# A change to a kernel

A Trainium2 kernel in raw Bass. Each change is traced through the code before it is run; then its result is given, and at the end why.

## The inputs

From the reference program:

~~~python
D_MODEL = 1024
BATCH = 1
SEQ = 512
DEPTH = 2
CTX_LEN = 256
GRID_W = 64
EPS = 1e-6
A_WIDTH = D_MODEL // 4
A_HEADS = 4
A_HEAD_DIM = A_WIDTH // A_HEADS
CHUNK = 128
B_WIDTH = D_MODEL // 2
B_HEADS = 4
B_V_DIM = B_WIDTH // B_HEADS
B_QK_DIM = B_V_DIM // 2
ROPE_AXIS_DIM = B_QK_DIM // 2
ROPE_THETA = 10000.0
Q_BLOCK = 128
C_WIDTH = D_MODEL // 4
C_CONV = 31
MIX_WIDTH = A_WIDTH + B_WIDTH + C_WIDTH
QK_COLS = B_HEADS * 2 * B_QK_DIM
COL_A = 0
COL_Q = COL_A + 2 * A_WIDTH
COL_K = COL_Q + QK_COLS
COL_V = COL_K + QK_COLS
COL_C = COL_V + B_WIDTH
IN_COLS = COL_C + 2 * C_WIDTH
D_FF = ((8 * D_MODEL // 3 + 127) // 128) * 128
FFN_CONV = 3
F32 = jnp.float32
HEAD_DIM = 64
A_HEADS_2 = 8
A_KV_HEADS = 2
A_GROUP = A_HEADS_2 // A_KV_HEADS
B_HEADS_2 = 8
NA_ROWS = 8
NA_COLS = 16
MLA_HEADS = 16
MLA_Q_LORA = 768
MLA_KV_LORA = 256
MLA_NOPE_DIM = 64
MLA_ROPE_DIM = 32
MLA_V_DIM = 64
D_FF_2 = 2816
CONV_WIDTH = 3
N_MOD = 6
DEEPNORM_ALPHA = (2 * DEPTH) ** 0.25
def setup_inputs(seed=0):
    out = dict(first_inputs(seed))
    for name, value in second_inputs(seed + 1).items():
        if name != "x":
            out[name + "_2"] = value
    return out
def setup_inputs(seed=0):
    import zlib
    import numpy as np
    out = dict(_drawn_inputs(seed))
    spreads = {}
    factors = {'ln_v_g': 3.447,
     'ln_v_b': 7.989,
     'b_s': 7.976,
     'q_norm_g': 6.572,
     'k_norm_g': 6.123,
     'subln_g': 2.703,
     'conv_b': 8.0,
     'ln_c_g': 4.355,
     'ln_c_b': 8.0,
     'ffn_conv_b': 5.193,
     'ctx_2': 8.0,
     'c_ctx_2': 4.069,
     'l0_q_gain_2': 8.0,
     'l0_k_gain_2': 8.0,
     'l0_rpb_2': 6.536,
     'l0_ln1_b_2': 2.817,
     'l0_conv_b_2': 8.0,
     'l0_ln2_b_2': 2.819,
     'l1_cq_gain_2': 8.0,
     'l1_ckv_gain_2': 8.0,
     'l1_w_uq_2': 5.805,
     'l1_ln1_b_2': 2.945,
     'l1_conv_b_2': 36.073,
     'l1_ln2_b_2': 2.876}
    for name, (base, spread) in spreads.items():
        noise = np.random.default_rng([zlib.crc32(name.encode()), seed]).standard_normal(out[name].shape)
        drawn = base * np.exp(spread * noise) if base else spread * noise
        out[name] = __import__('jax').numpy.asarray(drawn.astype(out[name].dtype))
    for name, factor in factors.items():
        out[name] = (out[name] * factor).astype(out[name].dtype)
    return out
~~~

## The kernel

This version passes the check below. Parts that the changes do not touch are left out, as marked.

~~~python
import math
from contextlib import ExitStack, contextmanager
import numpy as np
import concourse.bass as bass
from concourse import mybir
ALU = mybir.AluOpType
ACT = mybir.ActivationFunctionType
AX = mybir.AxisListType
F32 = mybir.dt.float32
F32R = mybir.dt.float32r
P = 128
D = 1024
DC = D // P
LAT, CTX = 512, 256
TOK = LAT + CTX
# ... lines 16 to 60 left out
    def __init__(self, name, w, kc, cols, toks, k0=0, m=P, regular=False):
        self.name, self.w, self.kc, self.cols, self.toks, self.k0, self.m = name, w, kc, cols, toks, k0, m
# ... lines 63 to 66 left out
def spans(toks):
    return [(0, LAT), (LAT, CTX)] if toks == TOK else [(0, toks)]
def build(nc, d, out):
# ... lines 70 to 119 left out
    with ctx:
# ... lines 121 to 137 left out
        big = lambda c: BIG[:, c * TOK:(c + 1) * TOK]
# ... lines 139 to 151 left out
        TMP = [place(f"TMP{i}", [P, TOK]) for i in range(3)]
        CST = place("CST", [P, CONST_COLS])
        ONES = place("ONES", [P, P])
# ... lines 155 to 158 left out
        SC = place("SC", [P, DC, 4])
        LAM = place("LAM", [P, 8])
        SM = place("SM", [P, 40])
        assert at[0] <= nc.sbuf_usable_end, (at[0], nc.sbuf_usable_end)
        IDENT, BONES = CST[:, 0:128], CST[:, 128:256]
# ... lines 164 to 167 left out
        MROW0 = [place(f"MROW0{i}", [P, 512], F32, pt0 + i * 2048) for i in range(2)]
# ... lines 169 to 181 left out
        MW = [place(f"MW{i}", [P, DC, 1024], F32, big0 + i * 32768) for i in range(2)]
# ... lines 183 to 198 left out
        PS = [bank(f"PS{i}") for i in range(4)]
        LIN = PS[0:2]
        STAT, AUX = PS[2], PS[3]
        biasd = nc.dram_tensor("bias_rows", (64, 120 * 64), F32, kind="Internal").ap()
        def sem(name):
            return ctx.enter_context(nc.semaphore(name))
        class S:
# ... lines 206 to 218 left out
            dve_step = sem("dve_step")
# ... lines 220 to 231 left out
            mod_ready = sem("mod_ready")
            sq_ready = sem("sq_ready")
            sq_used = sem("sq_used")
# ... lines 235 to 240 stand in the diff
            centered = sem("centered")
            h_mid = sem("h_mid")
            h_hi = sem("h_hi")
# ... lines 244 to 313 left out
            def seen(self, sem, n=1, lag=0):
                self.taken[sem] = self.taken.get(sem, 0) + n
                return self.value(self.taken, sem) - lag if self.taken[sem] > lag else 0
            def one(self, sem, at=None):
                if at is None:
                    self.made[sem] = self.made.get(sem, 0) + 1
                    at = self.value(self.made, sem)
                self.last = (sem, at)
                return 1
# ... lines 323 to 339 left out
        PARAMS = {}
# ... lines 341 to 368 left out
        def par(li, n, c=0, parts=slice(0, P)):
            part, r = PARAMS[li][0][n]
# ... lines 371 to 388 left out
        def tiles(w, x, body, per, tail=None):
            n, first = x.n, x.lead
# ... lines 391 to 409 left out
        def _(sp):
            w = Walk(sp)
            def load(x, j, t, s):
                slot = (x.t0 + s) % 2
# ... lines 414 to 426 left out
                cols = slice(c, c + m) if isinstance(c, int) else bass.ds(c, m)
# ... lines 428 to 435 left out
            def load_mod(li, half, name, j, s):
# ... lines 437 to 441 left out
                cols = slice(m * P, m * P + P) if isinstance(m, int) else bass.ds(m * P, P)
                sp.dma_start(MS[s][:], src[:, :, cols]).then_inc(S.ms_landed[s], 16)
            def load_up_loop(x, li, half):
                gate, val, f0 = x.w
                with w.loop((x.n - 2) // 2, {}) as i:
                    for s in range(2):
                        slot = (x.t0 + s) % 2
# ... lines 449 to 457 left out
            for li, L in enumerate(layers):
                first = lin.index(L["w_in"])
# ... lines 460 to 475 left out
        def _(pool):
# ... lines 477 to 553 left out
        def attention_groups(L):
            blk, l = L["blk"], L["l"]
            groups = []
# ... lines 557 to 576 left out
            else:
                for h in range(16):
                    groups.append(dict(q0=0, nq=LAT, j0=0, nj=NTC, kind="plain", h=h,
                                       maps=[(QHD[h % 2], KHD[h % 2], slice(0, 96))],
                                       v=lambda j, h=h: VTH[h % 2][:, j, :], rows=slice(64 * (h % 2), 64 * (h % 2) + 64), dst=h // 2))
            L["slots"] = [TMP[0][:, :], TMP[1][:, :]] + ([big(c) for c in range(12, 16)] if blk == 0 else
                                                        [big(5)] if l == 0 else [EXM[:, :]])
            L["scale"] = (96 if (blk == 1 and l == 1) else 64) ** -0.5
# ... lines 585 to 590 stand in the diff
        def stat_col(kind, s):
            return SM[:, 16 + 6 * kind + s:17 + 6 * kind + s]
        def slot_turned(L, kind, unit):
            return unit + 1 - len(L["slots"]) // (2 if kind == "diff" else 1)
        def o_psum(gcount, G):
            return AUX[G["rows"], 512 * (gcount % 2):512 * (gcount % 2) + G["nq"]]
        @block.tensor
        def _(pe):
# ... lines 599 to 601 left out
            def mm(o, a, b, start, stop):
                return pe.matmul(o, a, b, start=start, stop=stop)
            def tile(t, s, kc, m, toks, hi, lo):
                slot = s % 2
# ... lines 606 to 650 left out
            def mod_with(li, half, name):
                c0 = 2 * layers[min(li + 1, 3)]["blk"]
                def also(j, s):
# ... lines 654 to 656 left out
                    n = m // 2 if isinstance(m, int) else w.i + (12 * half + layers[li]["ffn"][half][0].lead // 2)
# ... lines 658 to 660 left out
                    for k in range(DC):
                        last = mm(AUX[0:2, 512 * s:512 * s + P], SC[:, k, c0:c0 + 2], MS[s][:, k, :], k == 0, k == DC - 1)
                    last.then_inc(S.mod_done, 1)
# ... lines 664 to 669 stand in the diff
                    ps = (STAT, AUX)[j % 2]
                    for c in range(DC):
# ... lines 672 to 706 stand in the diff
                    ps = (STAT, AUX)[turns[0] % 2]
                    turns[0] += 1
                    for k, (src, n, rows) in enumerate(b):
                        last = pe.transpose(ps[:, k * n:(k + 1) * n], src, IDENT[rows, rows])
                    last.then_inc(S.turned, w.one(S.turned))
            def turns_read():
                if positive(w.taken.get(S.turn_free, 0)):
                    pe.wait_ge(S.turn_free, w.taken.get(S.turn_free, 0))
            def rope(chunks):
                pe.wait_ge(S.rope_landed, 48 * (li + 1))
                for c in chunks:
                    pe.wait_ge(S.rope_in, w.seen(S.rope_in))
                    if before := w.seen(S.rot_free, 1, 1):
                        pe.wait_ge(S.rot_free, before)
                    mm(AUX[:, 0:LAT], ROT[:], big(c)[:, 0:LAT], True, True).then_inc(S.rot_done, w.one(S.rot_done))
            def softmax_units(todo, before_unit=None, with_unit=None):
                def scores(G, u):
                    for qt, kt, rows in G["maps"]:
                        if before := w.seen(S.exp_done, 1, 2):
                            pe.wait_ge(S.exp_done, before)
# ... lines 727 to 733 left out
                def turn_p(G, u):
                    pe.wait_ge(S.p_ready, w.seen(S.p_ready))
                    if before := w.seen(S.pt_ready, 1, 1):
                        pe.wait_ge(S.pt_ready, before)
                    src = L["slots"][G["pslot"][u]]
                    for j in range(G["nj"]):
                        last = pe.transpose(STAT[:, j * P:(j + 1) * P], src[:, j * P:(j + 1) * P], IDENT)
                    last.then_inc(S.t_done, w.one(S.t_done))
                def values(G):
                    pe.wait_ge(S.pt_ready, w.taken[S.pt_ready])
                    if before := w.seen(S.o_free, 1, 2):
                        pe.wait_ge(S.o_free, before)
                    o = o_psum(units[1], G)
                    units[1] += 1
# ... lines 748 to 753 stand in the diff
                        if before_unit:
                            before_unit(G, u)
                        G.setdefault("pslot", {})[u] = w.taken.get(S.exp_done, 0) % len(L["slots"])
# ... lines 757 to 763 left out
                pe.wait_ge(S.o_free, w.taken[S.o_free])
                pe.wait_ge(S.pt_ready, w.taken[S.pt_ready])
            pe.wait_ge(S.const_landed, 16)
            pe.wait_ge(S.ones_ready, 1)
            def turn_rows(n):
# ... lines 769 to 772 left out
                pe.transpose(AUX[:, 512:512 + rows], PSTG[n % 2][0:rows, :], IDENT[0:rows, 0:rows]).then_inc(S.par_turned, w.one(S.par_turned))
            turn_rows(0)
            for li, L in enumerate(layers):
# ... lines 776 to 785 left out
                if blk == 0:
                    pe.wait_ge(S.lam_in, w.seen(S.lam_in))
                    mm(AUX[:, 0:2], ONES[0:64, :], LAM[0:64, 0:2], True, True).then_inc(S.lam_done, w.one(S.lam_done))
                if li == 0:
                    def turn_rows0(n):
                        pe.wait_ge(S.row0_ready, n + 1)
                        for i in range(4):
                            m = 4 * n + i
                            last = pe.transpose(AUX[:, 2 * m:2 * m + 2], MROW0[n % 2][0:2, i * P:(i + 1) * P], IDENT[0:2, 0:2])
                        return last
                    pe.wait_ge(S.c_ready, 1)
                    pe.wait_ge(S.lam_exp, 1)
                    for n in range(2 * MODG):
                        g, half = n // 2, n % 2
# ... lines 800 to 806 stand in the diff
                            if half == 0:
                                last.then_inc(S.mod_done, w.one(S.mod_done))
                    turn_rows0(2 * MODG - 1).then_inc(S.mod_cols, w.one(S.mod_cols))
                    pe.wait_ge(S.mod_ready, w.seen(S.mod_ready))
                elif blk == 0:
                    norm([range(DC)], TOK, False, lambda c: X[:, c, :])
                if not (blk == 1 and l == 1):
                    linear(L["w_in"], HH, HL, None, S.h_ready)
                if blk == 0:
# ... lines 816 to 820 left out
                    for h in range(4):
                        pe.wait_ge(S.ws_landed, 16 * (4 * l + h + 1))
                        if before := w.seen(S.ws_copied, 1, 1):
                            pe.wait_ge(S.ws_copied, before)
                        if h == 0:
                            turns_read()
                        pe.transpose(AUX[:, 0:P], WSN[:], IDENT).then_inc(S.ws_turned, w.one(S.ws_turned))
                    pe.wait_ge(S.ws_copied, w.taken[S.ws_copied])
                    for c in range(2):
                        if before := w.seen(S.gate_free, 1, 1):
                            pe.wait_ge(S.gate_free, before)
# ... lines 832 to 836 left out
                    pe.wait_ge(S.gate_free, w.taken[S.gate_free])
# ... lines 838 to 843 left out
                    todo, groups = attention_groups(L)
                    softmax_units(todo)
                    norm([(c,) for c in range(4, 8)], T, False, big)
                elif l == 0:
# ... lines 848 to 854 left out
                    todo, groups = attention_groups(L)
                    softmax_units(todo)
                else:
# ... lines 858 to 913 left out
                    todo, groups = attention_groups(L)
# ... lines 915 to 930 left out
            for j in range(LAT // P):
                if before := w.seen(S.out_copied, 1, 2):
                    pe.wait_ge(S.out_copied, before)
# ... lines 934 to 938 left out
        def _(act):
# ... lines 940 to 942 left out
            EPSB = LAM[:, 7:8]
# ... lines 944 to 946 left out
            def split(t, s, kc, m):
                slot = s % 2
                act.wait_ge(S.slab_landed[slot], (t // 2 + 1) * 16)
                if positive(t - 1):
                    act.wait_ge(S.tile_done, t - 1)
                act.activation(SPH[slot][:, 0:kc, 0:m], RAW[slot][:, 0:kc, 0:m], ACT.Copy).then_inc(S.hi_ready, 1)
            def split_next(t, s, x, looped):
                if looped:
                    slot = (s + 1) % 2
                    i, off = looped
                    n = (off + 1) // 2
                    act.wait_ge(S.slab_landed[slot], i * 16 + 16 * (n + 1))
                    act.wait_ge(S.tile_done, t)
                    act.activation(SPH[slot][:, 0:x.kc, :], RAW[slot][:, 0:x.kc, :], ACT.Copy).then_inc(S.hi_ready, 1)
                elif t + 1 < n_tiles:
                    split(t + 1, s + 1, kc_of[t + 1], m_of[t + 1])
            def linear(x, evac, per=None, tail=None):
                def body(j, t, s):
# ... lines 965 to 967 left out
                    evac(j, t, x.t0 + s)
                    if isinstance(j, int) and j == x.n - 1 and lead_next.get(t + 1):
# ... lines 970 to 980 stand in the diff
                            if k > 2:
                                act.wait_ge(S.sq_added, w.taken.get(S.sq_added, 0) + k - 2)
                            act.wait_ge(*w.last)
                            act.activation(TMP[k % 2 if k else 2][:, 0:toks], chunk(c)[:, 0:toks], ACT.Square)\
# ... lines 985 to 993 stand in the diff
                            act.wait_ge(S.centered, w.seen(S.centered))
                        if before := w.seen(S.sq_used, 1, 2):
                            act.wait_ge(S.sq_used, before)
                        slot = w.made.get(S.sq_ready, 0) % 2
                        act.wait_ge(*w.last)
# ... lines 999 to 1009 stand in the diff
                    act.wait_ge(*w.last)
                    act.activation(HH[:, c, 0:w.toks], TMP[c % 2][:, 0:w.toks], ACT.Copy)\
                        .then_inc(S.h_hi, w.one(S.h_hi))
            def mix(c, src, toks):
                act.wait_ge(S.mix_in, w.seen(S.mix_in))
                act.wait_ge(*w.last)
                act.activation(HH[:, c, 0:toks], src[:, 0:toks], ACT.Copy).then_inc(S.mix_hi, w.one(S.mix_hi))
# ... lines 1017 to 1076 left out
            for li, L in enumerate(layers):
# ... lines 1078 to 1091 left out
                if li == 0:
                    norm([range(DC)], TOK, lambda c: X[:, c, :], D)
                if blk == 0:
                    act.wait_ge(S.lam_done, w.seen(S.lam_done))
                    act.wait_ge(*w.last)
                    act.activation(LAM[:, 2:4], AUX[:, 0:2], ACT.Exp).then_inc(S.lam_exp, w.one(S.lam_exp))
                if li == 0:
# ... lines 1099 to 1105 stand in the diff
                w.toks = TOK
                make_h()
                if blk == 0:
                    def evac(j, t, s):
# ... lines 1110 to 1112 left out
                        act.activation(big(c)[:, 0:toks], LIN[s % 2][:, 0:toks], ACT.Gelu_apprx_tanh if c < 4 else ACT.Copy)\
# ... lines 1114 to 1126 left out
                    for n, c in enumerate((16, 17)):
                        act.wait_ge(*w.last)
                        act.activation(HH[:, 6 + n, 0:T], big(c)[:, 0:T], ACT.Copy)\
                            .then_inc(S.mix_hi, w.one(S.mix_hi))
                    norm([(2, 3)], T, big, 256, True)
                    act.wait_ge(S.conv_done, l + 1)
                    read_turns([(VTA[:, 0:T // P, c * P:(c + 1) * P], T // P) for c in range(2)], P)
# ... lines 1134 to 1141 stand in the diff
                    act.wait_ge(S.sub_in, w.seen(S.sub_in))
                    norm([(c,) for c in range(4, 8)], T, big, P)
                    for c in range(4):
                        mix(2 + c, big(4 + c), T)
                elif l == 0:
                    def evac(j, t, s):
                        c = L["order"][j]
                        act.wait_ge(S.tile_done, t + 1)
                        act.wait_ge(*w.last)
                        act.activation(big(c), LIN[s % 2][:, 0:TOK], ACT.Copy)\
                            .then_inc(S.tile_free, w.one(S.tile_free, t + 1))
# ... lines 1153 to 1159 stand in the diff
                else:
                    def evac(j, t, s):
                        act.wait_ge(S.tile_done, t + 1)
                        toks = L["w_in"].toks[j]
                        if j < 2:
                            act.wait_ge(*w.last)
                            act.activation(RCK[:, j, :], LIN[s % 2][:, 0:TOK], ACT.Copy)\
# ... lines 1167 to 1177 left out
                    for c in range(2):
                        act.wait_ge(S.mix_in, w.seen(S.mix_in))
                        act.wait_ge(*w.last)
                        act.activation(CKH[:, c, :], RCK[:, c, :], ACT.Copy).then_inc(S.mix_hi, w.one(S.mix_hi))
                    norm([range(6)], LAT, lambda c: RCQ[:, c, :], 768)
                    for c in range(6):
                        act.wait_ge(S.mix_in, w.seen(S.mix_in))
                        act.wait_ge(*w.last)
                        act.activation(CQH[:, c, :], RCQ[:, c, :], ACT.Copy).then_inc(S.mix_hi, w.one(S.mix_hi))
# ... lines 1187 to 1218 left out
                    todo, groups = attention_groups(L)
# ... lines 1220 to 1265 left out
        def _(dve):
# ... lines 1267 to 1295 left out
            def sum_squares(grp, toks, chunk, dim, center):
# ... lines 1297 to 1309 left out
                for k, c in enumerate(grp):
                    if center:
                        dve.wait_ge(*w.last)
                        dve.scalar_tensor_tensor(out=chunk(c)[:, 0:toks], in0=AUX[:, 0:toks], scalar=-1.0 / dim, in1=chunk(c)[:, 0:toks], op0=ALU.mult, op1=ALU.add)\
                            .then_inc(S.centered, w.one(S.centered))
# ... lines 1315 to 1323 stand in the diff
                        dve.wait_ge(S.mean_done, w.seen(S.mean_done))
                        for c in grp:
# ... lines 1326 to 1334 stand in the diff
            def make_h(toks, normed, which, A, B):
                def lo(c):
                    dve.wait_ge(S.h_hi, w.seen(S.h_hi))
                    dve.wait_ge(*w.last)
                    dve.tensor_tensor(HL[:, c, 0:toks], TMP[c % 2][:, 0:toks], HH[:, c, 0:toks].bitcast(F32), ALU.subtract)\
                        .then_inc(S.h_ready, w.one(S.h_ready))
                for c in range(DC):
                    t = TMP[c % 2]
                    src = X[:, c, 0:toks]
                    if normed is not None:
                        dve.wait_ge(*w.last)
                        dve.tensor_tensor(t[:, 0:toks], src, normed[:, 0:toks], ALU.mult)\
                            .then_inc(S.dve_step, w.one(S.dve_step))
                        dve.wait_ge(*w.last)
                        src = t[:, 0:toks]
                    sp = spans(toks)
                    for n, (a, k) in enumerate(sp):
                        done = S.h_mid if n == len(sp) - 1 else S.dve_step
                        dve.wait_ge(*w.last)
                        dve.tensor_scalar(t[:, a:a + k], src[:, a:a + k], A(n, c), B(n, c), ALU.mult, ALU.add)\
                            .then_inc(done, w.one(done))
                    if c:
                        lo(c - 1)
                lo(DC - 1)
# ... lines 1359 to 1363 left out
            def rope(chunks, rows=slice(0, P), tabs=(COS, SIN), src=big, at=0, tmp=TMP[0]):
                for c in chunks:
# ... lines 1366 to 1371 left out
                    dve.tensor_tensor(x, x, tabs[0][rows, 0:LAT], ALU.mult).then_inc(S.dve_step, w.one(S.dve_step))
                    dve.wait_ge(*w.last)
                    dve.tensor_tensor(x, x, tmp[rows, 0:LAT], ALU.add).then_inc(S.dve_step, w.one(S.dve_step))
            def softmax_units(todo, with_unit=None):
# ... lines 1376 to 1390 left out
                            dve.scalar_tensor_tensor(out=ex[:, 0:LAT], in0=sc[:, 0:LAT], scalar=L["scale"], in1=b, op0=ALU.mult, op1=ALU.add)\
                                .then_inc(S.bias_free, w.one(S.bias_free))
                            dve.wait_ge(*w.last)
                            dve.tensor_scalar(ex[:, LAT:nk], sc[:, LAT:nk], L["scale"], None, ALU.mult)\
# ... lines 1395 to 1403 left out
                def weights(G, u):
# ... lines 1405 to 1422 left out
                    dve.tensor_scalar(stat_col(3, s1), stat_col(3, s1), LAM[:, 5:6], None, ALU.mult)\
                        .then_inc(S.dve_step, w.one(S.dve_step))
                    dve.wait_ge(*w.last)
                    dve.tensor_scalar(ex[:, 0:nk], ex[:, 0:nk], stat_col(3, s), None, ALU.mult)\
                        .then_inc(S.dve_step, w.one(S.dve_step))
# ... lines 1428 to 1430 left out
                def output(G):
# ... lines 1432 to 1437 left out
                    else:
                        dve.wait_ge(S.o_hi, w.seen(S.o_hi))
                        cols = slice(G["q0"], G["q0"] + G["nq"])
# ... lines 1441 to 1452 left out
            def residual(x, which, T):
# ... lines 1454 to 1464 left out
                linear(x, evac, {S.dve_step: 2 * (len(spans(T)) - 1)}, lambda t: (S.tile_free, t))
            dve.memset(LAM[:], EPS).then_inc(S.eps_ready, w.one(S.eps_ready))
            dve.wait_ge(S.par_turned, w.seen(S.par_turned))
            dve.tensor_copy(PCOL[:, 1, 0:32], AUX[:, 512:544]).then_inc(S.par_copied, w.one(S.par_copied))
            for t in range(2):
                split(t, t, kc_of[t], m_of[t])
            for li, L in enumerate(layers):
# ... lines 1472 to 1480 stand in the diff
                        dve.wait_ge(S.c_ready, 1)
                    dve.wait_ge(*w.last)
                    dve.tensor_copy(PCOL[:, part, 0:rows], AUX[:, 512:512 + rows]).then_inc(S.par_copied, w.one(S.par_copied))
                dve.wait_ge(*w.last)
                if blk == 0:
                    dve.wait_ge(*w.last)
                    dve.tensor_tensor(LAM[:, 0:1], par(li, "lq1"), par(li, "lk1"), ALU.mult)\
                        .then_inc(S.dve_step, w.one(S.dve_step))
# ... lines 1489 to 1493 left out
                    dve.tensor_tensor(LAM[:, 4:5], LAM[:, 3:4], LAM[:, 2:3], ALU.subtract)\
                        .then_inc(S.dve_step, w.one(S.dve_step))
# ... lines 1496 to 1498 left out
                    dve.tensor_scalar(LAM[:, 5:6], LAM[:, 4:5], -lam_init, None, ALU.add)\
                        .then_inc(S.dve_step, w.one(S.dve_step))
# ... lines 1501 to 1503 left out
                part, r = PARAMS[li][0]["b"]
                for n in range(2):
                    dve.wait_ge(*w.last)
                    dve.tensor_tensor(MOD[:, n, :], raw[:, 0:96].rearrange("p (m v) -> p v m", v=2)[:, n, :], PCOL[:, part, r:r + 48], ALU.add)\
                        .then_inc(S.dve_step, w.one(S.dve_step))
# ... lines 1509 to 1522 left out
                def A(k):
                    return lambda n, c: MUL[:, k, n, c:c + 1]
# ... lines 1525 to 1531 stand in the diff
                    norm([range(DC)], TOK, lambda c: X[:, c, :], D, lambda grp, RS: make_h(TOK, RS, 0, A(0), B(0)))
                else:
                    if l == 0:
                        dve.wait_ge(S.in_copied, 8)
                    make_h(TOK, None, 0, A(0), B(0))
                if blk == 0:
                    taps = [(k, c) for c in range(2) for k in range(CONV) ]
                    width = CONVW if l == 0 else LAT
                    def conv_steps(j):
                        if j == 0:
                            dve.wait_ge(S.bias_filled, 32)
                            dve.wait_ge(*w.last)
                            dve.memset(YP[:], 0.0).then_inc(S.dve_step, w.one(S.dve_step))
                        if j in (2, 3):
# ... lines 1546 to 1549 left out
                            for n, (a, k) in enumerate(sp):
                                o = PAD + a + (PAD if n else 0)
                                dve.wait_ge(*w.last)
                                dve.tensor_tensor(YP[:, c, o:o + k], big(16 + c)[:, a:a + k], big(18 + c)[:, a:a + k], ALU.mult)\
                                    .then_inc(S.dve_step, w.one(S.dve_step))
                        if j >= 4:
                            todo = taps[4 * (j - 4):4 * (j - 4) + 4]
                            for k, c in todo:
# ... lines 1558 to 1560 left out
                                if k == 0:
                                    dve.wait_ge(*w.last)
                                    dve.tensor_scalar(acc, y, wk, par(li, "cb", c), ALU.mult, ALU.add)\
                                        .then_inc(S.dve_step, w.one(S.dve_step))
                                else:
                                    dve.wait_ge(*w.last)
                                    dve.scalar_tensor_tensor(out=acc, in0=y, scalar=wk, in1=acc, op0=ALU.mult, op1=ALU.add)\
                                        .then_inc(S.dve_step, w.one(S.dve_step))
# ... lines 1569 to 1579 left out
                    dve.memset(SM[:, 14:15], 0.0).then_inc(S.conv_done, w.one(S.conv_done))
                    def affine(gn, bn, done):
                        def apply(grp, RS):
                            for n, c in enumerate(grp):
                                dve.wait_ge(*w.last)
                                dve.tensor_tensor(big(c)[:, 0:T], big(c)[:, 0:T], RS[:, 0:T], ALU.mult)\
                                    .then_inc(S.dve_step, w.one(S.dve_step))
# ... lines 1587 to 1593 left out
                    dve.memset(SM[:, 13:14], 0.0).then_inc(S.mean_in, w.one(S.mean_in))
# ... lines 1595 to 1598 left out
                    dve.memset(SM[:, 12:13], 0.0).then_inc(S.va_ready, w.one(S.va_ready))
                    for h in range(4):
                        dve.wait_ge(S.ws_turned, w.seen(S.ws_turned))
                        dve.wait_ge(*w.last)
                        dve.tensor_copy(WST[:, h, :], AUX[:, 0:P]).then_inc(S.ws_copied, w.one(S.ws_copied))
# ... lines 1604 to 1615 left out
                    def gain(n, toks):
                        def apply(grp, RS):
                            c = grp[0]
                            dve.wait_ge(*w.last)
# ... lines 1620 to 1627 stand in the diff
                    dve.memset(SM[:, 11:12], 0.0).then_inc(S.qk_ready, w.one(S.qk_ready))
                    dve.wait_ge(*w.last)
                    dve.memset(SM[:, 10:11], 0.0).then_inc(S.soft_in, w.one(S.soft_in))
                    todo, groups = attention_groups(L)
                    softmax_units(todo)
                    dve.wait_ge(*w.last)
                    dve.memset(SM[:, 9:10], 0.0).then_inc(S.sub_in, w.one(S.sub_in))
                    def sub(grp, RS):
                        c = grp[0]
                        dve.wait_ge(*w.last)
                        dve.tensor_tensor(big(c)[:, 0:T], big(c)[:, 0:T], RS[:, 0:T], ALU.mult)\
                            .then_inc(S.dve_step, w.one(S.dve_step))
# ... lines 1640 to 1642 left out
                    norm([(c,) for c in range(4, 8)], T, big, P, sub)
                    for c in range(4):
                        mix_lo(2 + c, big(4 + c), T)
                elif l == 0:
                    linear(L["w_in"], lambda j, t, s: None)
                    def gain(grp, RS):
                        c = grp[0]
# ... lines 1650 to 1656 stand in the diff
                    dve.memset(SM[:, 11:12], 0.0).then_inc(S.qk_ready, w.one(S.qk_ready))
                    dve.wait_ge(*w.last)
                    dve.memset(SM[:, 10:11], 0.0).then_inc(S.kv_in, w.one(S.kv_in))
                    dve.wait_ge(*w.last)
                    dve.memset(SM[:, 9:10], 0.0).then_inc(S.soft_in, w.one(S.soft_in))
                    todo, groups = attention_groups(L)
                    softmax_units(todo)
                else:
                    linear(L["w_in"], lambda j, t, s: None)
                    def gain_of(chunk, n, toks):
                        def apply(grp, RS):
# ... lines 1668 to 1674 left out
                    for c in range(2):
                        dve.wait_ge(S.mix_hi, w.seen(S.mix_hi))
                        dve.wait_ge(*w.last)
                        dve.tensor_tensor(CKL[:, c, :], RCK[:, c, :], CKH[:, c, :].bitcast(F32), ALU.subtract)\
                            .then_inc(S.dve_step, w.one(S.dve_step))
                    norm([range(6)], LAT, cq, 768, gain_of(cq, "cqg", LAT))
                    for c in range(6):
                        dve.wait_ge(S.mix_hi, w.seen(S.mix_hi))
                        dve.wait_ge(*w.last)
                        dve.tensor_tensor(CQL[:, c, :], RCQ[:, c, :], CQH[:, c, :].bitcast(F32), ALU.subtract)\
                            .then_inc(S.dve_step, w.one(S.dve_step))
                    dve.wait_ge(S.rope_landed, 48 * li + 16)
                    dve.wait_ge(*w.last)
                    dve.memset(SM[:, 10:11], 0.0).then_inc(S.rope_in, w.one(S.rope_in))
# ... lines 1689 to 1692 left out
                    for b in range(2):
                        dve.wait_ge(*w.last)
                        dve.tensor_copy(KHD[b][rot, :], KR[rot, :]).then_inc(S.dve_step, w.one(S.dve_step))
                    dve.wait_ge(*w.last)
                    dve.memset(SM[:, 11:12], 0.0).then_inc(S.kr_ready, w.one(S.kr_ready))
                    dve.wait_ge(*w.last)
                    dve.memset(SM[:, 10:11], 0.0).then_inc(S.kr_ready, w.one(S.kr_ready))
# ... lines 1700 to 1702 left out
                    def query_read(h):
                        dve.wait_ge(S.tile_free, L["heads"][h][0].t0 + 1)
                        dve.wait_ge(*w.last)
                        dve.memset(SM[:, 12:13], 0.0).then_inc(S.rope_in, w.one(S.rope_in))
# ... lines 1707 to 1721 left out
                    todo, groups = attention_groups(L)
# ... lines 1723 to 1732 left out
                def postnorm(gn, bn):
                    def apply(grp, RS):
# ... lines 1735 to 1822 left out
~~~

## The check

Each version is built for the chip and then run in the instruction-level simulator with its race detector on. The run must end, and the outputs must be finite and agree with the reference within bounds. A version can fail by a data race, a semaphore race, a deadlock, NaN or inf, wrong values, a read of memory that it has not written, or a refusal by the build. The simulator fills memory that was never written with NaN and refuses most reads of bytes that still belong to an earlier tile. The race detector takes semaphore waits and drains, with what follows from them, as order. Queue order serves between TensorE's matmuls and transposes, except in the row-tile case below; on another engine it does not order a compute instruction's write after an earlier compute instruction's read, whatever the distance. It also counts as data races, when nothing orders them, two engines on one PSUM bank and 32-partition quadrant, reads included; two matmuls from different row tiles of one tiling mode into one bank and quadrant; and two Pool instructions in which different Q7 cores both read or both write the same 16 partitions, the cores being counted from each operand's start partition. A wait on an engine's compute instruction covers its earlier compute instructions. Most reads of SBUF or PSUM bytes last written under another tensor's name are refused, padding included.

## Change 1, to the kernel above

~~~diff
--- before.py
+++ after.py
@@ -235,6 +235,8 @@
             sq_part = sem("sq_part")
             sq_added = sem("sq_added")
             std_ready = sem("std_ready")
+            rs_ready = sem("rs_ready")
+            rs_done = sem("rs_done")
             rs_free = sem("rs_free")
             mean_in = sem("mean_in")
             mean_done = sem("mean_done")
@@ -585,6 +587,10 @@
             for g, G in enumerate(groups):
                 G["g"] = g
             return [(G, u) for G in groups for u in range(G["nq"] // P)], groups
+        def norm_cols(n, toks, full):
+            e = 1 if full else 2
+            k = toks // P * e
+            return e, STAT[:, 896 + 16 * (n % 2):896 + 16 * (n % 2) + k], SM[:, 16 + 12 * (n % 2):16 + 12 * (n % 2) + k]
         def many(grp):
             return len(grp) >= 6
         AHEAD = 2
@@ -664,6 +670,7 @@
                 return also
             def turn_tokens(j0, n, first):
                 pe.wait_ge(S.x_landed[j0 > 0], 16 * first)
+                rs_read()
                 for j in range(j0, j0 + n):
                     if before := w.seen(S.in_copied, 1, 2):
                         pe.wait_ge(S.in_copied, before)
@@ -672,35 +679,53 @@
                         last = pe.transpose(ps[:, c * P:(c + 1) * P], XSTG[:, j * D + c * P:j * D + (c + 1) * P], IDENT)
                     last.then_inc(S.in_turned_tile, w.one(S.in_turned_tile))
                 pe.wait_ge(S.in_copied, w.taken[S.in_copied])
+            def rs_read():
+                if w.taken.get(S.rs_free, 0):
+                    pe.wait_ge(S.rs_free, w.taken[S.rs_free])
             def norm(groups, toks, center, chunk, full=True):
-                for grp in groups:
+                rs_read()
+                def statistics(n, grp):
+                    e, cols, _ = norm_cols(n, toks, full)
+                    if before := w.seen(S.std_ready, 1, 2):
+                        pe.wait_ge(S.std_ready, before)
                     if center:
                         pe.wait_ge(S.mean_in, w.seen(S.mean_in))
                         parts = [TMP[0]] if many(grp) else [chunk(c) for c in grp]
-                        for a, n in spans(toks):
+                        for a, m in spans(toks):
                             for k, part in enumerate(parts):
-                                last = mm(AUX[:, a:a + n], ONES[:], part[:, a:a + n], k == 0, k == len(parts) - 1)
+                                last = mm(AUX[:, a:a + m], ONES[:], part[:, a:a + m], k == 0, k == len(parts) - 1)
                         last.then_inc(S.mean_done, w.one(S.mean_done))
                     if many(grp):
-                        if before := w.seen(S.std_ready, 1, 1):
-                            pe.wait_ge(S.std_ready, before)
                         pe.wait_ge(S.sq_added, w.seen(S.sq_added, len(grp) - 1))
-                        for a, n in spans(toks):
-                            last = mm(STAT[:, a:a + n], ONES[:], TMP[2][:, a:a + n], True, True)
-                        last.then_inc(S.sq_used, w.one(S.sq_used))
-                        continue
-                    for k, c in enumerate(grp):
-                        if k == 0:
-                            if before := w.seen(S.std_ready, 1, 1):
-                                pe.wait_ge(S.std_ready, before)
-                        pe.wait_ge(S.sq_ready, w.seen(S.sq_ready))
-                        slot = w.taken[S.sq_ready] % 2 ^ 1
-                        for a, n in spans(toks):
-                            last = mm(STAT[:, a:a + n], ONES[:] if full else BONES, TMP[slot][:, a:a + n],
-                                      k == 0, k == len(grp) - 1)
-                        last.then_inc(S.sq_used, w.one(S.sq_used))
-                pe.wait_ge(S.std_ready, w.taken[S.std_ready])
+                        squares = [TMP[2]]
+                    else:
+                        first = w.taken.get(S.sq_ready, 0)
+                        pe.wait_ge(S.sq_ready, w.seen(S.sq_ready, len(grp)))
+                        squares = [TMP[(first + k) % 2] for k in range(len(grp))]
+                    for j in range(toks // P):
+                        for k, sq in enumerate(squares):
+                            last = mm(cols[:, e * j:e * j + e], sq[:, j * P:(j + 1) * P], ONES[:, 0:1] if full else BONES[:, 0:P:64],
+                                      k == 0, k == len(squares) - 1)
+                    w.made[S.sq_used] = w.made.get(S.sq_used, 0) + len(squares)
+                    last.then_inc(S.sq_used, len(squares))
+                def broadcast(n):
+                    e, _, rs = norm_cols(n, toks, full)
+                    pe.wait_ge(S.rs_ready, w.seen(S.rs_ready))
+                    if before := w.seen(S.rs_free, 1, 1):
+                        pe.wait_ge(S.rs_free, before)
+                    for j in range(toks // P):
+                        for h in range(e):
+                            m = P // e
+                            last = mm(STAT[m * h:m * h + m, j * P:(j + 1) * P], rs[:, e * j + h:e * j + h + 1].to_broadcast([P, m]), IDENT, True, True)
+                    last.then_inc(S.rs_done, w.one(S.rs_done))
+                n0 = w.made.get(S.rs_done, 0)
+                statistics(n0, groups[0])
+                for n in range(len(groups)):
+                    if n + 1 < len(groups):
+                        statistics(n0 + n + 1, groups[n + 1])
+                    broadcast(n0 + n)
             def turn_chunks(batches):
+                rs_read()
                 for b in batches:
                     if before := w.seen(S.turn_free, 1, 2):
                         pe.wait_ge(S.turn_free, before)
@@ -748,6 +773,7 @@
                     for j in range(G["nj"]):
                         last = mm(o, G["v"](G["j0"] + j), PT[:, j, 0:G["nq"]], j == 0, j == G["nj"] - 1)
                     last.then_inc(S.o_done, w.one(S.o_done))
+                rs_read()
                 for n in range(len(todo) + AHEAD + 1):
                     if n < len(todo):
                         G, u = todo[n]
@@ -800,7 +826,7 @@
                         if half == 0:
                             pe.wait_ge(S.mod_landed[g % 2], 16 * DC * (g // 2 + 1))
                         for k in range(DC):
-                            last = mm(STAT[0:2, 512 * half:512 * half + 512], SC[:, k, 0:2], MW[g % 2][:, k, 512 * half:512 * half + 512], k == 0, k == DC - 1)
+                            last = mm(LIN[half][0:2, 0:512], SC[:, k, 0:2], MW[g % 2][:, k, 512 * half:512 * half + 512], k == 0, k == DC - 1)
                         last.then_inc(S.row0_done, w.one(S.row0_done))
                         if n:
                             last = turn_rows0(n - 1)
@@ -970,11 +996,15 @@
                         split_next(t + 1, x.t0 + s + 1, x, None)
                         w.last = (S.hi_ready, t + 3)
                 tiles(w, x, body, per or {}, tail or (lambda t: (S.hi_ready, t + 1)))
-            def norm(groups, toks, chunk, dim, center=False):
+            def norm(groups, toks, chunk, dim, center=False, full=True):
+                def root():
+                    e, cols, std = norm_cols(w.made.get(S.std_ready, 0), toks, full)
+                    if before := w.seen(S.rs_done, 1, 2):
+                        act.wait_ge(S.rs_done, before)
+                    act.wait_ge(*w.last)
+                    act.activation(std, cols, ACT.Sqrt, scale=1.0 / dim, bias=EPSB).then_inc(S.std_ready, w.one(S.std_ready))
                 for grp in groups:
                     if many(grp):
-                        if before := w.seen(S.rs_free, 1, 1):
-                            act.wait_ge(S.rs_free, before)
                         for k, c in enumerate(grp):
                             if center:
                                 act.wait_ge(S.centered, w.seen(S.centered))
@@ -985,9 +1015,7 @@
                                 .then_inc(S.sq_part, w.one(S.sq_part))
                         w.seen(S.sq_added, len(grp) - 1)
                         act.wait_ge(S.sq_used, w.seen(S.sq_used))
-                        act.wait_ge(*w.last)
-                        act.activation(TMP[2][:, 0:toks], STAT[:, 0:toks], ACT.Sqrt, scale=1.0 / dim, bias=EPSB)\
-                            .then_inc(S.std_ready, w.one(S.std_ready))
+                        root()
                         continue
                     for c in grp:
                         if center:
@@ -999,11 +1027,7 @@
                         act.activation(TMP[slot][:, 0:toks], chunk(c)[:, 0:toks], ACT.Square)\
                             .then_inc(S.sq_ready, w.one(S.sq_ready))
                     act.wait_ge(S.sq_used, w.taken[S.sq_used])
-                    if before := w.seen(S.rs_free, 1, 1):
-                        act.wait_ge(S.rs_free, before)
-                    act.wait_ge(*w.last)
-                    act.activation(TMP[2][:, 0:toks], STAT[:, 0:toks], ACT.Sqrt, scale=1.0 / dim, bias=EPSB)\
-                        .then_inc(S.std_ready, w.one(S.std_ready))
+                    root()
             def make_h():
                 for c in range(DC):
                     act.wait_ge(S.h_mid, w.seen(S.h_mid))
@@ -1099,7 +1123,7 @@
                     for n in range(2 * MODG):
                         act.wait_ge(S.row0_done, w.seen(S.row0_done))
                         act.wait_ge(*w.last)
-                        act.activation(MROW0[n % 2][0:2, :], STAT[0:2, 512 * (n % 2):512 * (n % 2) + 512], ACT.Copy)\
+                        act.activation(MROW0[n % 2][0:2, :], LIN[n % 2][0:2, 0:512], ACT.Copy)\
                             .then_inc(S.row0_ready, w.one(S.row0_ready))
                 if blk == 0 and l:
                     norm([range(DC)], TOK, lambda c: X[:, c, :], D)
@@ -1134,8 +1158,8 @@
                     mix(0, big(0), T)
                     mix(1, big(1), T)
                     read_turns([(VT[:, :, c * P:(c + 1) * P], NTC) for c in range(4)], P)
-                    norm([(c,) for c in range(8, 12)], TOK, big, 64)
-                    norm([(c,) for c in range(4, 8)], T, big, 64)
+                    norm([(c,) for c in range(8, 12)], TOK, big, 64, full=False)
+                    norm([(c,) for c in range(4, 8)], T, big, 64, full=False)
                     act.wait_ge(S.soft_in, w.seen(S.soft_in))
                     todo, groups = attention_groups(L)
                     softmax_units(todo)
@@ -1153,7 +1177,7 @@
                     linear(L["w_in"], evac)
                     read_turns([(VTG[:, :, :], NTC)], P)
                     read_turns([(VT[:, :, c * P:(c + 1) * P], NTC) for c in range(4)], P)
-                    norm([(c,) for c in (4, 0, 1, 2, 3)], TOK, big, 64)
+                    norm([(c,) for c in (4, 0, 1, 2, 3)], TOK, big, 64, full=False)
                     act.wait_ge(S.soft_in, w.seen(S.soft_in))
                     todo, groups = attention_groups(L)
                     softmax_units(todo)
@@ -1315,9 +1339,14 @@
                     if k > 1:
                         add(k - 1)
                 add(len(grp) - 1)
-            def norm(groups, toks, chunk, dim, apply, center=False):
-                RS = TMP[2]
-                for grp in groups:
+            def reciprocal(toks, full):
+                dve.wait_ge(S.std_ready, w.seen(S.std_ready))
+                _, _, rs = norm_cols(w.taken[S.std_ready] - 1, toks, full)
+                dve.wait_ge(*w.last)
+                dve.reciprocal(rs, rs).then_inc(S.rs_ready, w.one(S.rs_ready))
+            def norm(groups, toks, chunk, dim, apply, center=False, full=True):
+                RS = STAT
+                for n, grp in enumerate(groups):
                     if many(grp):
                         sum_squares(grp, toks, chunk, dim, center)
                     elif center:
@@ -1326,9 +1355,11 @@
                             dve.wait_ge(*w.last)
                             dve.scalar_tensor_tensor(out=chunk(c)[:, 0:toks], in0=AUX[:, 0:toks], scalar=-1.0 / dim, in1=chunk(c)[:, 0:toks], op0=ALU.mult, op1=ALU.add)\
                                 .then_inc(S.centered, w.one(S.centered))
-                    dve.wait_ge(S.std_ready, w.seen(S.std_ready))
-                    dve.wait_ge(*w.last)
-                    dve.reciprocal(RS[:, 0:toks], RS[:, 0:toks]).then_inc(S.dve_step, w.one(S.dve_step))
+                    if n == 0:
+                        reciprocal(toks, full)
+                    if n + 1 < len(groups):
+                        reciprocal(toks, full)
+                    dve.wait_ge(S.rs_done, w.seen(S.rs_done))
                     apply(grp, RS)
                     dve.wait_ge(*w.last)
                     dve.memset(SM[:, 15:16], 0.0).then_inc(S.rs_free, w.one(S.rs_free))
@@ -1472,9 +1503,7 @@
                 blk, l, T = L["blk"], L["l"], L["T"]
                 if li == 0:
                     sum_squares(range(DC), TOK, lambda c: X[:, c, :], D, False)
-                    dve.wait_ge(S.std_ready, w.seen(S.std_ready))
-                    dve.wait_ge(*w.last)
-                    dve.reciprocal(TMP[2][:, 0:TOK], TMP[2][:, 0:TOK]).then_inc(S.dve_step, w.one(S.dve_step))
+                    reciprocal(TOK, True)
                 for part, (rows, _) in enumerate(PARAMS[li][1]):
                     dve.wait_ge(S.par_turned, w.seen(S.par_turned))
                     if li == 0 and part:
@@ -1525,7 +1554,8 @@
                 def B(k):
                     return lambda n, c: MOD[:, n, 24 * k + c:24 * k + c + 1]
                 if li == 0:
-                    make_h(TOK, TMP[2], 0, A(0), B(0))
+                    dve.wait_ge(S.rs_done, w.seen(S.rs_done))
+                    make_h(TOK, STAT, 0, A(0), B(0))
                     dve.wait_ge(*w.last)
                     dve.memset(SM[:, 15:16], 0.0).then_inc(S.rs_free, w.one(S.rs_free))
                 elif blk == 0:
@@ -1620,8 +1650,8 @@
                             dve.scalar_tensor_tensor(out=big(c)[:, 0:toks], in0=big(c)[:, 0:toks], scalar=par(li, n), in1=RS[:, 0:toks], op0=ALU.mult, op1=ALU.mult)\
                                 .then_inc(S.rope_in, w.one(S.rope_in))
                         return apply
-                    norm([(c,) for c in range(8, 12)], TOK, big, 64, gain("kg", TOK))
-                    norm([(c,) for c in range(4, 8)], T, big, 64, gain("qg", T))
+                    norm([(c,) for c in range(8, 12)], TOK, big, 64, gain("kg", TOK), full=False)
+                    norm([(c,) for c in range(4, 8)], T, big, 64, gain("qg", T), full=False)
                     dve.wait_ge(S.rope_landed, 48 * (li + 1))
                     rope(range(4, 12))
                     dve.wait_ge(*w.last)
@@ -1650,7 +1680,7 @@
                         dve.wait_ge(*w.last)
                         dve.scalar_tensor_tensor(out=big(c)[:, 0:TOK], in0=big(c)[:, 0:TOK], scalar=par(li, "kg" if c == 4 else "qg"), in1=RS[:, 0:TOK], op0=ALU.mult, op1=ALU.mult)\
                             .then_inc(S.rope_in, w.one(S.rope_in))
-                    norm([(c,) for c in (4, 0, 1, 2, 3)], TOK, big, 64, gain)
+                    norm([(c,) for c in (4, 0, 1, 2, 3)], TOK, big, 64, gain, full=False)
                     dve.wait_ge(S.rope_landed, 48 * (li + 1))
                     rope((4, 0, 1, 2, 3))
                     dve.wait_ge(*w.last)
~~~

### Trace

1. Hunks, in the diff's order.
- Semaphores `rs_ready` and `rs_done` are added.
- `norm_cols(n, toks, full)` gives `e`, columns of STAT at 896 + 16·(n%2), and columns of SM at 16 + 12·(n%2).
- `turn_tokens`, `turn_chunks` and PE `softmax_units` gain `rs_read()`.
- PE `norm` becomes `statistics` (token sums into the STAT columns) and `broadcast` (reciprocals spread over STAT[:, 0:toks]), with statistics one group ahead.
- Row-0 modulation moves from STAT to LIN[half] on PE and ACT.
- ACT `norm` takes its root from the STAT columns into SM through `root()`, and its `rs_free` waits go.
- DVE `norm` takes reciprocals in SM and applies RS = STAT.
- li 0 uses `reciprocal(TOK, True)` and `make_h(TOK, STAT, ...)`.
- Four call sites on ACT and DVE pass `full=False`.

2. Sizes. PSUM has 16 KiB per partition, and four PS tiles share it. The statistics index STAT up to 896 + 16 + 12 = 924, so it needs more than 512 fp32 columns, and 4 × 1024 × 4 B is exactly 16 KiB. STAT is therefore two banks: columns 0–511 in its bank 0, 512–1023 in its bank 1. The statistics columns always lie in bank 1. A broadcast with toks = 512 stays in bank 0; with toks = 768 it covers columns 512–767 of bank 1 as well.

3. SM bounds. `full=False`, toks = 768: k = 6·2 = 12, slots 16–27 and 28–39. SM is 40 wide, so it fits. The dummy memsets use columns 8–15, clear of these.

4. Arithmetic of the new matmuls. Statistics: stationary sq[:, 128 tokens], moving ONES[:, 0:1], giving [128 tokens, 1]. For `BONES[:, 0:P:64]` the moving operand has two columns, 0 and 64, one per half. Broadcast: `rs[...].to_broadcast([P, m])` against IDENT gives rs[t] on m partitions; for e = 2 the halves go to partitions 0–63 and 64–127. K is 128 throughout, so there is no second row tile. Each accumulation group finishes before the next `start=True`, so clearing bank bits loses no partial sum. The values close.

5. Row 0 in LIN. Does matmul n overwrite LIN[n%2] before ACT has copied n−2? `turn_rows0(n - 2)` precedes it on PE at trip n−1, with `pe.wait_ge(S.row0_ready, n + 1)` inside, so row n−2 has been copied. After the loop `turn_rows0(2*MODG - 1)` waits for the last copy before the first linear. This is closed.

6. li 0 norm. There is one group: statistics(0), ACT root, DVE reciprocal, `rs_ready`, broadcast(0), `rs_done`, then make_h reads STAT. Every bank 1 access lies on that chain. `rs_read` at later entries waits for `rs_free` 1, so nothing here is loose.

7. Deadlock. In a five-group norm, PE runs s0, s1, b0, s2, b1, s3, and so on. `root(n)` waits for `rs_done` with lag 2, i.e. b(n−2), which PE issues before s(n). b(n) needs reciprocal(n) and apply(n−1); DVE performs reciprocal(n) before apply(n−1), and needs only root(n). No cycle forms.

8. Multi-group norm at 768 tokens: `norm([(c,) for c in range(8, 12)], TOK, big, 64, full=False)`. Relative to this norm's start, count groups 0–3.
- PE s0 writes bank 1 statistics and raises sq_used; ACT `root()` 0 reads them; DVE does reciprocal 0 and raises `rs_ready` to 1.
- PE s1 writes the other column set in bank 1; ACT is then allowed root(1) by `act.wait_ge(S.sq_used, ...)`.
- PE b0 waits `pe.wait_ge(S.rs_ready, w.seen(S.rs_ready))`, which is reciprocal 0 only, and the earlier apply's `rs_free`. It then writes STAT[0:64 and 64:128, 512:768] for j = 4, 5, in bank 1.
Question: is b0's write ordered against root(1)'s read of bank 1? root(1) waits for s1, which precedes b0, and `rs_done` with lag 2, an older broadcast. b0 waits for reciprocal 0, which precedes root(1). Neither covers the other: s1 releases root(1) while b0 is free to run once `rs_ready` is 1. The columns differ (512–767 against 896–907 or 912–923) but the bank and all four quadrants are the same. By the Trainium skill's PSUM page, a TensorE write beside a ScalarE read in one bank and quadrant collides even at disjoint columns. This is a conflict.

9. A second pair in the same norm. DVE `apply(0)` runs after `rs_done` 1 and reads `RS[:, 0:toks]`, columns 0–767, so bank 1. PE s2 follows b0. Its waits are `std_ready` with lag 2 (root 0) and `sq_ready` for group 2. ACT squares group 2 after root(1); that square waits only `sq_used` with lag 2 and its own engine. None includes apply(0)'s `rs_free`; only b1, issued after s2, waits for that. So s2 writes bank 1 while DVE may be reading it. The middle trips repeat this with s3 against apply(1).

10. A third, within ACT and DVE: root(2) waits for `rs_done` of b0, not for apply(0). ACT reads bank 1 while apply(0) may read bank 1. Reads against reads count on one bank and quadrant.

11. Smaller norms. `norm(..., range(4, 8), T, ...)` with T = 512 keeps RS in bank 0 and statistics in bank 1, so the same loop is clean there. In a multi-group norm the layout holds for 512 tokens only. The blk 1 call over (4, 0, 1, 2, 3) passes TOK and repeats step 8.

12. Removed ACT waits. The old `rs_free` wait guarded TMP[2], and also ordered ACT's X reads after DVE's preceding apply. Within a norm `TMP[2]` now holds only squares or their sum, read by PE and covered by `sq_used`. Whether X is otherwise ordered depends on left-out lines, so nothing is claimed from it.

13. Weighing. Steps 8–10 rest on printed lines and on missing order, so a detector that follows semaphores should report them on any schedule. Values appear right and no cycle was found. The forecast is a PSUM bank conflict in the first 768-token multi-group norm of a blk 0 layer, between broadcast(0) and root(1) or between statistics(2) and apply(0).

Verdict before the run: it fails with a data race (chance of passing: 5 in 100).

### Result

The version failed with a data race.

~~~text
PsumBankConflict: PSUM bank conflict (core 0): Activation READ(PS2) and the earlier PE WRITE(PS2) both use PSUM bank 5, partitions 0-31, and nothing orders them: the earlier instruction is PE instruction #1297 and engine Activation is only synchronized with PE instructions through #1288.
Prior Instruction I-2852 :  PE Matmult out=[dt.float32@PS2_set+512:[[1024, 64], [1, 128]]] in=[dt.float32@CST_70_set:[[288, 128], [1, 128]], dt.float32@SM_78_set+36:[[40, 128], [0, 64]]] start_tensor_calc=True stop_tensor_calc=True tile_size=(128, 64) tile_position=(0, 0) 
Current Instruction I-14540 : ACT Activation wait:S[sq_ready]>=6 out=[dt.float32@SM_78_set+16:[[40, 128], [1, 12]]] in=[dt.float32@PS2_set+896:[[1024, 128], [1, 12]], dt.float32@LAM_77_set+7:[[8, 128], [1, 1]], 0.015625, 0] func=ActivationFunctionType.Sqrt  update:S[std_ready]++1
~~~

## Trying a fix

Step 8 found this. The earlier PE write, I-2852 at `PS2_set+512`, is group 0's broadcast for token block 4; its SM offset 36 is 16 + 12 + 8. The ACT root I-14540 reads `PS2_set+896` for group 1, synchronized only through #1288. Steps 9 and 10 share the cure: statistics outside STAT.

~~~diff
--- before.py
+++ after.py
@@ -591,5 +591,5 @@
             e = 1 if full else 2
             k = toks // P * e
-            return e, STAT[:, 896 + 16 * (n % 2):896 + 16 * (n % 2) + k], SM[:, 16 + 12 * (n % 2):16 + 12 * (n % 2) + k]
+            return e, LIN[n % 2][:, 0:k], SM[:, 16 + 12 * (n % 2):16 + 12 * (n % 2) + k]
         def many(grp):
             return len(grp) >= 6
~~~

Statistics and roots now use LIN, broadcasts and applies use STAT, so the three pairs share no bank. Alternate groups take different LIN tiles, and each broadcast follows its own root, so later LIN writes are ordered. On entry, `sq_ready` or `sq_added` should cover the last evacuations and score reads. The risk is a left-out LIN reader, or a hazard exposed by the removed `rs_free` waits; `lam_done` orders the printed X norm. No space is added. Chance of passing: 82 in 100.

The patched version passed the check.

The pass bears out that moving the statistics to `LIN[n % 2]` removes the conflict that the message reported. It adds no order between broadcast(0) and root(1); the two now use different banks. The patched version was not run on a chip. It cures the fault with no added wait, so the one-group lead and the broadcasts stay. The try leaned on left-out lines for LIN's last readers; the pass shows no conflict there in the simulator. No run tested the removed `rs_free` waits alone.

## Why change 1 failed

The deciding rule, from the message and the Trainium skill's PSUM page: two engines on one bank and quadrant need an order, even at disjoint columns.

Before the change, STAT held only the sums during a norm. PE waited for `std_ready` with lag 1 before the next group's sums, and DVE applied from `TMP[2]`.

A chip would be harmed when the accesses overlap: the page measures PSUM_COLLISION and mostly wrong data for the reader. Not run there.

The trace in hindsight. Step 8 decided it: its pair, broadcast(0) against root(1), is the pair named.

One step holds a false count: step 1 says four call sites on ACT and DVE pass `full=False`, while the diff has six, three on each engine. Step 8's "which precedes root(1)" is loose: no wait orders reciprocal 0 against root(1), and what counts is that reciprocal 0 needs only root(0). The forecast rests on neither.

Steps 9 and 10, `statistics` or `root` against the DVE apply, were not reported, since the failing run stopped at its first conflict. The patched version lacks them: its statistics lie in LIN, while apply reads STAT. Steps 4, 5 and 7 (values, row 0, deadlock) are borne out for the simulator by the pass of the patched version, which keeps those waits and matmuls apart from where the statistics lie.

Step 11's "with T = 512" depends on `L["T"]`, set in left-out lines; step 12 rightly left X open for the same reason.

To carry over. When a change puts small statistics in a PSUM tile that a pipelined loop also overwrites, take the widest call, and find which banks and quadrants each slice reaches. Where two engines touch one bank and 32-partition quadrant, check that waits, directly or through a chain, order each access against the neighbouring group's, even at disjoint columns, or place one of the slices in another bank.
